# A change to a kernel

A Trainium2 kernel in raw Bass. Each change is traced through the code before it is run; then its result is given, and at the end why.

## The inputs

From the reference program:

~~~python
D_MODEL = 1024
BATCH = 1
SEQ = 256
DEPTH = 2
N_HEADS = 16
QK_NOPE_DIM = 64
QK_ROPE_DIM = 32
QK_DIM = QK_NOPE_DIM + QK_ROPE_DIM
V_HEAD_DIM = 64
Q_LORA_RANK = 384
KV_LORA_RANK = 256
ROPE_THETA = 10000.0
Q_BLOCK = 128
HYENA_WIDTH = 1024
HYENA_ORDER = 2
SHORT_CONV_WIDTH = 3
FILTER_EMB_DIM = 33
FILTER_HIDDEN = 64
DECAY_TARGET = 1e-2
FAST_DECAY_PCT = 0.3
SLOW_DECAY_PCT = 1.5
N_EXPERTS = 16
EC_CAPACITY_FACTOR = 2
EXPERT_FF = 1408
N_BRANCHES = 2
RMS_EPS = 1e-6
COL_Q = 0
COL_KV = COL_Q + Q_LORA_RANK
COL_KROPE = COL_KV + KV_LORA_RANK
COL_HYENA = COL_KROPE + QK_ROPE_DIM
COL_GATE = COL_HYENA + (HYENA_ORDER + 1) * HYENA_WIDTH
IN_COLS = COL_GATE + N_BRANCHES * D_MODEL
kernel_name = "hybrid_mla_hyena_ec_moe_encoder"
~~~

The reference program's inputs, by name, type and shape:

~~~text
x: float32 [1, 256, 1024]
norm1_w: float32 [2, 1024]
w_in: float32 [2, 1024, 5792]
q_a_norm_w: float32 [2, 384]
w_q_b: float32 [2, 384, 1536]
kv_a_norm_w: float32 [2, 256]
w_kv_b: float32 [2, 256, 2048]
q_norm_w: float32 [2, 96]
k_norm_w: float32 [2, 96]
short_conv_w: float32 [2, 3, 3072]
short_conv_b: float32 [2, 3072]
filt_w1: float32 [2, 33, 64]
filt_b1: float32 [2, 64]
filt_freq1: float32 [2, 64]
filt_w2: float32 [2, 64, 64]
filt_b2: float32 [2, 64]
filt_freq2: float32 [2, 64]
filt_w3: float32 [2, 64, 2048]
filt_skip: float32 [2, 2, 1024]
w_attn_branch: float32 [2, 1024, 1024]
w_hyena_branch: float32 [2, 1024, 1024]
w_out: float32 [2, 1024, 1024]
norm2_w: float32 [2, 1024]
router_w: float32 [2, 1024, 16]
expert_w_gate: float32 [2, 16, 1024, 1408]
expert_w_up: float32 [2, 16, 1024, 1408]
expert_w_down: float32 [2, 16, 1408, 1024]
~~~

## The kernel

This version passes the check below. Parts that the changes do not touch are left out, as marked.

~~~python
from contextlib import ExitStack
import concourse.bass as bass
from concourse import mybir
F32 = mybir.dt.float32
ALU = mybir.AluOpType
ACT = mybir.ActivationFunctionType
AX = mybir.AxisListType
ds = bass.ds
P = 128
D, S, DEPTH = 1024, 256, 2
SB, DB = S // P, D // P
NH, NOPE, ROPE, VD = 16, 64, 32, 64
# ... lines 13 to 17 left out
E, FF = 16, 1408
# ... lines 19 to 24 left out
NF_TILES = FF // P
# ... lines 26 to 28 left out
NF = 384
HW = 512
EPS = 1e-6
FREE = 1
X_FREE = 3
UNIT = DB * 512
NU, RING, RING_UNITS = 17, 5, 14
SLOT_AT = (0, 4096, 9984, 14080, 18176)
SLOT = DB * FF
M1AT = 8192
M2AT = M1AT + DB * LAT
IA = 6
# ... lines 41 to 47 stand in the diff
    return b // 4 % 3 * DB + b // 12 * 4 + b % 4
UNITS_IN_SLOT = [sum(unit_slot(n) == s for n in range(RING_UNITS)) for s in range(RING)]
C_ID = 0
C_COS = P
C_SIN = C_COS + SB * HALF
C_IOTA = C_SIN + SB * HALF
C_ONES = C_IOTA + P
# ... lines 55 to 63 stand in the diff
ROUND = 12582912.0
PI_BELOW = 3.1415925
# ... lines 66 to 74 left out
def build(nc, x, vecs, fvecs, qkw_in, consts_in, decay_in, w_lat, w_q_b, units_in,
          filt12, filt3, w_ga, w_gbu, w_down, out):
    with ExitStack() as ctx:
# ... lines 78 to 81 left out
        ring = sb("ring", 2 * SLOT)
        region = sb("region", 12 * 1024 + SPARE + DB * S + 3072)
        R = region[:, 0:12 * 1024]
        aT_t = region[:, 12 * 1024 + SPARE:12 * 1024 + SPARE + DB * S]
        W = region[:, 12 * 1024 + SPARE + DB * S:12 * 1024 + SPARE + DB * S + 3072]
        xt = sb("x", SB * D)
        xnT_t = sb("xnT", DB * S)
        uT_t = sb("uT", 24 * S)
        cst = sb("consts", C_N)
# ... lines 91 to 95 left out
        def bank(b, n=512, off=0, rows=P, row0=0):
            return ps_t[row0:row0 + rows, b, off:off + n]
        ident = cst[:, C_ID:C_ID + P]
        x3 = xt[:, :].rearrange("p (b d) -> p b d", b=SB)
        xnT = xnT_t[:, :].rearrange("p (i s) -> p i s", i=DB)
        xn2 = xnT_t[:, :].rearrange("p (b d) -> p b d", b=SB)
        uT = uT_t[:, :].rearrange("p (c s) -> p c s", s=S)
        aT = aT_t[:, :].rearrange("p (i s) -> p i s", s=S)
# ... lines 104 to 107 left out
        k4 = R[:, k0:2 * k0].rearrange("p (b h c) -> p b h c", b=SB, h=NH)
        v_t = R[:, 2 * k0:2 * k0 + SB * D].rearrange("p (b c) -> p b c", b=SB)
        w3 = R[:, 8192:8192 + 2048]
        w12 = R[0:64, 10240:10432]
        h2T = R[:, 10432:10432 + P]
        h1T = R[0:64, 10688:10688 + S]
        rr = R[0:64, 10944:10944 + 768]
# ... lines 115 to 131 stand in the diff
        rpA = uT_t[:, 3072:3584].rearrange("p (h t c) -> p h t c", h=NH, t=2)
        rpB = uT_t[:, 3584:4096].rearrange("p (h t c) -> p h t c", h=NH, t=2)
# ... lines 134 to 150 left out
        ones = cst[:, C_ONES:C_ONES + 1]
# ... lines 152 to 165 left out
        hsum, hinv, hskip = small[:, 288:304], small[:, 304:320], small[:, 320:336]
        krB = uT_t[:, 2600:2664].rearrange("p (b t c) -> p b t c", b=SB, t=2)
# ... lines 168 to 175 stand in the diff
            if n >= RING_UNITS:
                return R[:, (n - RING_UNITS) * UNIT:(n - RING_UNITS + 1) * UNIT]
            a = SLOT_AT[unit_slot(n)]
            return ring[:, a:a + UNIT]
        def unit8(n):
            return unit(n).rearrange("p (i c) -> p i c", i=DB)
# ... lines 182 to 186 left out
        wgbu = ring[:, 0:GBU]
        wu = [ring[:, SLOT - A_COLS + i * FF:SLOT - A_COLS + (i + 1) * FF] for i in range(DB)]
        wd = R[:, 0:NF_TILES * D].rearrange("p (r d) -> p r d", r=NF_TILES)
        names = """one_dve consts_in dft_in vec_in fvec_in qkw_in filt_in decay_in wqb_in wgbu_in wu_tail_in out_done
        norm1_rms r_dve r2_dve xT_psum xw_dve xw_act r_psum xnT_dve lat_psum lat_rms lat_ready latT_psum latT_dve latT_act
# ... lines 192 to 199 stand in the diff
        pick_dve xs_psum xs_dve gsel_dve gselT_psum gselT_act gate_a gate_done up_done sil_act hid_dve hT_psum hT_dve
# ... lines 201 to 210 left out
        def _(sp):
            for L in range(DEPTH):
                def unit_is_used(n):
                    if n == 0:
# ... lines 215 to 224 stand in the diff
                    for t in range(SB):
                        sp.dma_start(x3[:, t], x[0, t * P:(t + 1) * P]).then_inc(x_in[t], 16)
                else:
                    sp.wait_ge(s["post_dve"], L * 4 + FREE)
                    sp.dma_start(vec[:, :], vecs[L]).then_inc(s["vec_in"], 16)
                sp.wait_ge(s["up_done"], L * E + FREE)
                for k in range(2):
                    cols = slice(DB * LAT // 2 * k, DB * LAT // 2 * (k + 1))
                    sp.dma_start(ring[:, M1AT + cols.start:M1AT + cols.stop], w_lat[L, :, cols]).then_inc(wlat_in[k], 16)
                sp.dma_start(unit(1), units_in[L, 1]).then_inc(unit_in[unit_slot(1)], 16)
                sp.dma_start(m2, w_q_b[L].rearrange("(i p) c -> p i c", p=P)).then_inc(s["wqb_in"], 16)
                sp.dma_start(unit(0), units_in[L, 0]).then_inc(unit_in[unit_slot(0)], 16)
                sp.dma_start(qkw[:, :], qkw_in[ds(L, 1), :].to_broadcast([P, 2 * QK])).then_inc(s["qkw_in"], 16)
                if L == 0:
                    sp.dma_start(cst[:, C_F:C_N], consts_in[:, C_F:C_N]).then_inc(s["dft_in"], 16)
                sp.wait_ge(s["xs_dve"], L * NG + FREE)
                sp.dma_start(fvec[:, :], fvecs[L]).then_inc(s["fvec_in"], 16)
                def load_gate_a(e):
                    sp.dma_start(wg_a[e % 2], w_ga[L * E + e]).then_inc(wga_in[e % 2], 16)
                def load_gate_b_up(e):
                    sp.dma_start(wgbu, w_gbu[L * E + e]).then_inc(s["wgbu_in"], 16)
                def load_gate_b_up_first(k):
                    cols = (slice(0, SLOT_AT[2]), slice(SLOT_AT[2], GBU))[k]
                    sp.dma_start(wgbu[:, cols], w_gbu[L * E, :, cols]).then_inc(s["wgbu_in"], 16)
                def load_gate_b_up_last(e):
                    for cols, arrived in ((slice(0, A_COLS), "wgbu_in"), (slice(A_COLS, 2 * SLOT - A_COLS), "wu_tail_in")):
                        sp.dma_start(wgbu[:, cols], w_gbu[L * E + e, :, cols]).then_inc(s[arrived], 16)
                def load_down(e):
                    sp.dma_start(R[:, 0:NF_TILES * D], w_down[L * E + e]).then_inc(wd_in[0], 16)
                def load_down_block(e, b, arrived):
                    cols = slice(CT * D * b, CT * D * b + len(TILES[b]) * D)
                    sp.dma_start(R[:, cols], w_down[L * E + e, :, cols]).then_inc(arrived, 16)
                for n in range(2, RING_UNITS):
                    if n == 3:
                        sp.wait_ge(s["q_psum"], (L + 1) * 6)
                    if n >= RING:
                        unit_is_used(n - RING)
                    sp.dma_start(unit(n), units_in[L, n]).then_inc(unit_in[unit_slot(n)], 16)
                for k, (reader, count) in enumerate((("prod_dve", 2), ("prod_dve", 4), ("yf_dve", 4))):
                    sp.wait_ge(s[reader], L * 4 + count)
                    sp.dma_start(unit(RING_UNITS + k), units_in[L, RING_UNITS + k]).then_inc(late_in[k], 16)
                unit_is_used(9)
                unit_is_used(10)
# ... lines 268 to 273 stand in the diff
                for b in range(FB):
                    unit_is_used(RING_UNITS + b)
                    load_down_block(0, b, wd_in[0])
                sp.wait_ge(s["lgT_psum"], L + 1)
                sp.wait_ge(s["norm2_rms"], L + 1)
                load_gate_a(1)
                for e in range(1, E):
                    if e < E - 1:
                        sp.wait_ge(s["gate_a"], L * E + e)
                        load_gate_a(e + 1)
                    sp.wait_ge(s["up_done"], L * E + e + FREE)
                    (load_gate_b_up if e < E - 1 else load_gate_b_up_last)(e)
                    sp.wait_ge(s["o_psum"], L * E + e + FREE)
# ... lines 287 to 291 left out
            sp.wait_ge(s["x_dve"], DEPTH * E * 4 + X_FREE)
            sp.dma_start(out.rearrange("a (b p) d -> p (a b) d", p=P), x3).then_inc(s["out_done"], 16)
            sp.wait_ge(s["out_done"], 16)
        @block.gpsimd
        def _(pool):
            for L in range(DEPTH):
# ... lines 298 to 309 left out
                pool.drain()
# ... lines 311 to 318 left out
                for it in range(4):
# ... lines 320 to 325 stand in the diff
            tp = nc.tensor.transpose
# ... lines 327 to 331 left out
            for n in ("gate_done", "up_done", "o_psum"):
                pe.sem_inc(s[n], FREE)
            for L in range(DEPTH):
# ... lines 335 to 402 left out
                for g in range(6):
# ... lines 404 to 410 left out
                    if g == 1:
                        pe.wait_ge(s["consts_in"], 16)
                        pe.wait_ge(s["sin_act"], 2 * L + 1)
                        mm(bank(7, S), w12[:, 64:64 + P], h1T, start=True, stop=True).then_inc(s["filt_psum"], 1)
                unit_arrived(L, 0)
                for g in range(8):
# ... lines 417 to 421 left out
                    for i in range(KVB):
                        m = mm(bank((3 + g % 6) % 7), latT[:, QB + i, t * P:(t + 1) * P], wkv[:, i, c * 512:(c + 1) * 512],
# ... lines 424 to 441 stand in the diff
                for _ in range(6):
# ... lines 443 to 445 left out
                for h in range(NH + 1):
# ... lines 447 to 474 left out
                    if h >= 1:
                        pe.wait_ge(s["pT_dve"], L * NH + g + 1)
                        if g % 2 == 1:
                            if g >= 3:
                                pe.wait_ge(s["oT_act"], L * (NH // 2) + g // 2)
                            for kb in range(SB):
                                for hd in (g - 1, g):
                                    m = mm(bank(7, S, rows=VD, row0=VD * (hd % 2)), v_t[:, kb, hd * VD:(hd + 1) * VD],
                                           pT_t[:, hd % 2, kb], start=kb == 0, stop=kb == SB - 1)
                            m.then_inc(s["pv_psum"], 1)
                next_gates()
                pe.wait_ge(s["conv_dve"], (L + 1) * 24)
                pe.wait_ge(s["oT_act"], (L + 1) * (NH // 2))
                def filter_time(it):
# ... lines 489 to 587 stand in the diff
                        pe.wait_ge(s["xmid_dve"], L * 4 + 2 * c + t + 1)
                        for b in (2 * c, 2 * c + 1):
                            for i in (2 * b, 2 * b + 1):
                                m = tp(bank(b, P, i % 2 * S + t * P), x3[:, t, i * P:(i + 1) * P], ident)
                            if t == 1:
                                m.then_inc(s["xn2T_psum"], 1)
                pe.wait_ge(s["merged_dve"], L * 8 + 7)
                for c in range(2):
                    n = 15 + c
                    unit_arrived(L, n)
                    for t in range(SB):
                        if c and t:
                            x_transposed(0)
                        for k in range(DB):
                            if c == 0 and t == 0 and k == DB - 1:
                                pe.wait_ge(s["merged_dve"], (L + 1) * 8)
# ... lines 604 to 702 left out
        def _(act):
            af = nc.scalar.activation
# ... lines 705 to 717 left out
            for L in range(DEPTH):
# ... lines 719 to 757 left out
                for g in range(6):
# ... lines 759 to 761 left out
                    af(q_t[:, t, c * 512:(c + 1) * 512], bank((3 + g) % 7), ACT.Copy).then_inc(s["q_act"], 1)
# ... lines 763 to 767 left out
                for t in range(SB):
                    act.wait_ge(s["kv_dve"], L * 8 + 4 * t + 2)
                    af(ksq[:, t], k4[:, t, :, 0:NOPE], ACT.Square).then_inc(s["ksq_act"], 1)
                act.dma_start(decay, decay_in).then_inc(s["decay_in"], 16)
                act.wait_ge(s["qkss_dve"], L + 1)
                af(rqk[:, :], ssqk[:, :], ACT.Sqrt, bias=eps, scale=1.0 / QK).then_inc(s["qkrms_act"], 1)
# ... lines 774 to 776 left out
                for h in range(NH + 1):
                    if h < NH:
                        act.wait_ge(s["qkT_psum"], L * NH + h + 1)
                        af(qkT[0:QK, h % 2], bank(2, rows=QK), ACT.Copy).then_inc(s["qkT_act"], 1)
# ... lines 781 to 787 left out
                    if h >= 1 and h % 2 == 0:
                        g = h - 1
                        act.wait_ge(s["pv_psum"], L * (NH // 2) + g // 2 + 1)
                        af(aT[:, g // 2], bank(7, S), ACT.Copy).then_inc(s["oT_act"], 1)
# ... lines 792 to 831 stand in the diff
                        af(W[:, t * HW:(t + 1) * HW], x3[:, t, c * HW:(c + 1) * HW], ACT.Square,
                           accum_out=(n2, n2b)[c][:, t:t + 1])
                    act.drain()
# ... lines 835 to 857 left out
                with act.Fori(0, E) as e:
                    n = L * E + e
                    act.wait_ge(s["gate_done"], n + 1 + FREE)
# ... lines 861 to 869 left out
        def _(dve):
            tt, ts, stt = nc.vector.tensor_tensor, nc.vector.tensor_scalar, nc.vector.scalar_tensor_tensor
            recip, copy, reduce = nc.vector.reciprocal, nc.vector.tensor_copy, nc.vector.tensor_reduce
# ... lines 873 to 908 left out
            for L in range(DEPTH):
# ... lines 910 to 984 left out
                for t in range(SB):
# ... lines 986 to 1001 left out
                    dve.drain()
# ... lines 1003 to 1006 left out
                for h in range(NH + 1):
                    g = h - 1
                    if h >= 1:
# ... lines 1010 to 1012 left out
                        dve.drain()
# ... lines 1014 to 1023 left out
                    if h >= 1:
                        dve.wait_ge(s["pT_psum"], L * NH + g + 1)
                        copy(W[:, 1024 + 512 * (g % 2):1536 + 512 * (g % 2)], bank(5 + g % 2)).then_inc(s["pT_dve"], 1)
                    if h < NH - 1:
                        conv(L, next(blocks))
# ... lines 1029 to 1082 stand in the diff
                        dve.wait_ge(s["y_psum"], L * 8 + 2 * it + jj + 1)
# ... lines 1084 to 1091 stand in the diff
                            m = stt(uT[:, b0 + r], uT[:, b0 + r], hinv[:, k:k + 1], uT[:, 8 * (n + 1) + b0 + r],
                                    ALU.mult, ALU.mult)
# ... lines 1094 to 1110 stand in the diff
                    c, t = k // 2, k % 2
                    dve.wait_ge(s["wout_psum"], L * 4 + k + 1)
                    xc = x3[:, t, c * 512:(c + 1) * 512]
                    tt(xc, xc, bank(4 + k), ALU.add).then_inc(s["xmid_dve"], 1)
# ... lines 1115 to 1123 left out
                copy(lgT, bank(4, S)).then_inc(s["lgT_dve"], 1)
# ... lines 1125 to 1127 left out
                dve.drain()
                tt(lmax[:, 0:2], lmax[:, 0:2], n2[:, 0:2], ALU.mult).then_inc(s["lmax_dve"], 1)
                dve.wait_ge(s["lexp_act"], L + 1)
                recip(lmax[:, 2:4], lmax[:, 2:4])
                dve.drain()
# ... lines 1133 to 1137 left out
                dve.drain()
# ... lines 1139 to 1151 left out
                with dve.Fori(0, NG) as g:
# ... lines 1153 to 1164 left out
                    for q in range(GROUP):
# ... lines 1166 to 1171 left out
                        dve.wait_ge(s["sil_act"], n + 1 + FREE)
                        dve.wait_ge(s["up_done"], n + 1 + FREE)
                        tt(hid_e[:, 0:2 * P], sil[:, 0:2 * P], bank(3, 2 * P), ALU.mult)
                        tt(hid_e[0:ROWS_LAST, 2 * P:FT], sil[0:ROWS_LAST, 2 * P:FT],
                           bank(3, P, 2 * P, rows=ROWS_LAST), ALU.mult).then_inc(s["hid_dve"], 1)
                        dve.wait_ge(s["hT_psum"], n + 1)
                        copy(hT[:, 0:2 * P + ROWS_LAST], bank(5, 2 * P + ROWS_LAST)).then_inc(s["hT_dve"], 1)
                        dve.wait_ge(s["o_psum"], n + 1 + FREE)
                        copy(o_sb[:, 512:1024], bank(1)).then_inc(s["o_dve"], 1)
                        for k in range(4):
                            t, c = k // 2, k % 2
                            dve.wait_ge(s["y2_psum"], n * 4 + k + 1)
                            xc = x3[:, t, c * 512:(c + 1) * 512]
# ... lines 1185 to 1201 stand in the diff
    for at, tab in ((C_COS, np.cos(ang)), (C_SIN, np.sin(ang))):
        c[:, at:at + SB * HALF] = tab.reshape(SB, P, HALF).transpose(1, 0, 2).reshape(P, -1)
    c[:, C_IOTA:C_IOTA + P] = np.arange(P)[None] % CAP + 1
    c[:, C_ONES] = 1.0
    pos = np.arange(S, dtype=f32)
    tm = pos / f32(S)
# ... lines 1208 to 1221 stand in the diff
    import numpy as np
    from concourse.bass_utils import run_bass_kernel_spmd
    a = {k: np.asarray(v) for k, v in inputs.items()}
    def cols(v):
        return v.reshape(DEPTH, -1, P).transpose(0, 2, 1)
# ... lines 1227 to 1240 left out
    w_in = k_major(a["w_in"])
    kv0, rope0, hy0 = QR, QR + KVR, QR + KVR + ROPE
    gate0 = hy0 + 3 * D
    w_lat = np.concatenate([w_in[..., 0:QR], w_in[..., rope0:hy0], w_in[..., kv0:rope0]], 3).reshape(DEPTH, P, -1)
    w_kv = k_major(a["w_kv_b"]).reshape(DEPTH, P, KVB, NH, 2, NOPE).transpose(0, 1, 2, 4, 3, 5)
    units = [w_kv.reshape(DEPTH, P, UNIT)]
    def half(w, c0):
        return w[..., c0:c0 + HW].reshape(DEPTH, P, UNIT)
    w_a, w_h, w_o = k_major(a["w_attn_branch"]), k_major(a["w_hyena_branch"]), k_major(a["w_out"])
# ... lines 1250 to 1256 stand in the diff
    filt12[:, :, 64:128] = a["filt_w2"]
    consts, decay = constants()
    w_gate, w_up = (k_major_experts(a[w], range(DB)) for w in ("expert_w_gate", "expert_w_up"))
    feed = {
        "x_in": a["x"], "vecs": vecs, "fvecs": fvecs, "qkw": qkw, "consts": consts, "decay": decay,
        "w_lat": w_lat, "w_q_b": a["w_q_b"], "units": np.stack(units, 1), "filt12": filt12,
# ... lines 1263 to 1268 left out
    for name, v in feed.items():
        v = np.ascontiguousarray(v)
        arrays[name + "_dram"] = v
        args.append(nc.dram_tensor(name + "_dram", v.shape, mybir.dt.from_np(v.dtype), kind="ExternalInput").ap())
    args.append(nc.dram_tensor("out_dram", (1, S, D), F32, kind="ExternalOutput").ap())
# ... lines 1274 to 1276 left out
~~~

## The check

Each version is built for the chip and then run in the instruction-level simulator with its race detector on. The run must end, and the outputs must be finite and agree with the reference within bounds. A version can fail by a data race, a semaphore race, a deadlock, NaN or inf, wrong values, a read of memory that it has not written, or a refusal by the build. The simulator fills memory that was never written with NaN and refuses most reads of bytes that still belong to an earlier tile.

## Change 1, to the kernel above

~~~diff
--- before.py
+++ after.py
@@ -41,7 +41,7 @@
 UP_TAIL = IA - (DB - IA)
 A_COLS = IA * FF
 GBU = 2 * SLOT - A_COLS
-SPARE = NF_TILES * D + A_COLS - 12 * 1024 - DB * S - 3072 + 256
+SPARE = NF_TILES * D + A_COLS - 12 * 1024 - DB * S - 3072 + 1280
 def unit_slot(n):
     return (n + 4) % RING
 def uT_block(b):
@@ -55,9 +55,10 @@
 C_EPS = C_ONES + 1
 C_SUM = C_EPS + 1
 C_F = C_SUM + E
-C_IF = C_F + SB * NF
-C_FEAT = C_IF + 3 * S
+C_IF = C_F + NF
+C_FEAT = C_IF + 4 * P
 C_N = C_FEAT + S
+NK = NF // 4
 KSC = QR + KVR
 TWO_PI = 6.283185307179586
 TWO_PI_PARTS = (6.28125, 0.0019350051879882812, 3.0199159795074593e-07)
@@ -115,17 +116,16 @@
         habs = R[:, 10688:11712]
         spec = R[:, 0:8192].rearrange("p (n b c) -> p n b c", n=2, b=4)
         z_t = R[:, 8192:10240].rearrange("p (h b c) -> p h b c", h=2, b=SB)
-        prod = R[:, 10240:12288].rearrange("p (k c) -> p k c", k=4)
+        ab = R[0:NK, 10240:12288].rearrange("p (k c) -> p k c", k=4)
         lat = W[:, 0:SB * LAT].rearrange("p (b c) -> p b c", b=SB)
         latT = W[:, SB * LAT:SB * LAT + 5 * S].rearrange("p (i s) -> p i s", s=S)
         p_t = W[:, 0:1024].rearrange("p (t b k) -> p t b k", t=2, b=SB)
         pT_t = W[:, 1024:2048].rearrange("p (t b k) -> p t b k", t=2, b=SB)
         qkT = W[:, 2048:3072].rearrange("p (t c) -> p t c", t=2)
         decay = region[:, 12 * 1024:12 * 1024 + 2048].rearrange("p (b c) -> p b c", b=SB)
-        hflt = W[:, 2048:3072].rearrange("p (b c) -> p b c", b=SB)
-        yT_t = W[:, 0:1536].rearrange("p (b c) -> p b c", b=3)
-        prod2 = W[:, 1536:3072].rearrange("p (b c) -> p b c", b=3)
-        sg = W[:, 0:1024].rearrange("p (t c) -> p t c", t=2)
+        hflt = W[:, 0:2048].rearrange("p (h b c) -> p h b c", h=2, b=SB)
+        terms = W[0:NK, 0:2048].rearrange("p (k c) -> p k c", k=4)
+        yf = region[0:NK, 12 * 1024:12 * 1024 + 2048].rearrange("p (k c) -> p k c", k=4)
         gm_t = W[:, 1024:2048].rearrange("p (t c) -> p t c", t=2)
         qsq = uT_t[:, 3072:6144].rearrange("p (b h c) -> p b h c", b=SB, h=NH)
         ksq = aT_t[:, :].rearrange("p (b h c) -> p b h c", b=SB, h=NH)
@@ -168,8 +168,9 @@
         qsq_rows = uT_t[:, 3072:6144].rearrange("p (r c) -> p r c", c=QK)
         ksq_rows = aT_t[:, :].rearrange("p (r c) -> p r c", c=NOPE)
         pos_flat = uT_t[:, 5440:5440 + SB * E]
-        sg_early = [ring[:, M1AT + i * 512:M1AT + (i + 1) * 512] for i in range(3)]
-        sg_early.append(region[:, 12 * 1024 + 2048:12 * 1024 + 2560])
+        sg = [ring[:, M1AT + i * 512:M1AT + (i + 1) * 512] for i in range(3)]
+        sg += [region[:, 12 * 1024 + 2048 + i * 512:12 * 1024 + 2560 + i * 512] for i in range(3)]
+        sg += [W[:, 2048 + i * 512:2560 + i * 512] for i in range(2)]
         m1 = ring[:, M1AT:M2AT].rearrange("p (i c) -> p i c", i=DB)
         m2 = ring[:, M2AT:M2AT + QB * NH * QK].rearrange("p (i c) -> p i c", i=QB)
         def unit(n):
@@ -192,8 +193,8 @@
         filt_psum arg_dve sin_act q_psum q_act kv_psum kv_dve ksq_act qkss_dve qkrms_act qw_pool kw_pool rqk_dve qkr_pool qkw_scaled qk_ready
         proj_psum conv_act conv_dve
         qkT_psum qkT_act score_psum max_dve exp_act p_dve pT_psum pT_dve pv_psum oT_act
-        f3_psum h_dve habs_act habs_pool dft_psum hsum_psum spec_dve swap_act
-        zT_psum z_act zf_psum prod_dve shift_act yf_dve y_psum post_dve
+        f3_psum h_dve habs_act habs_pool dft_psum hsum_psum hodd_act spec_dve
+        zT_psum z_act zf_psum odd_act b_dve b_pool prod_dve yf_dve y_psum post_dve
         gate_psum branch_psum sig_act merged_dve
         wout_psum xmid_dve norm2_rms xn2_act xn2T_psum xn2T_dve xn2T_act lgT_psum lgT_dve lg_psum lmax_dve lexp_act
         aff_dve affT_psum pos_dve pos_psum
@@ -215,10 +216,10 @@
                         sp.wait_ge(s["kv_psum"], (L + 1) * 8)
                     elif n < 7:
                         sp.wait_ge(s["proj_psum"], L * 24 + 4 * n)
-                    elif n < 15 and (n - 7) % 4 < 2:
-                        sp.wait_ge(s["gate_psum"], L * 8 + (4 if n < 11 else 8))
+                    elif n < 11:
+                        sp.wait_ge(s["gate_psum"], L * 8 + (4 if n < 9 else 8))
                     elif n < 15:
-                        sp.wait_ge(s["branch_psum"], L * 8 + (4 if n < 11 else 8))
+                        sp.wait_ge(s["branch_psum"], L * 8 + (4 if n < 13 else 8))
                     else:
                         sp.wait_ge(s["wout_psum"], L * 4 + 2 * (n - 14))
                 if L == 0:
@@ -268,6 +269,7 @@
                 load_gate_a(0)
                 unit_is_used(11)
                 unit_is_used(12)
+                sp.wait_ge(s["merged_dve"], L * 8 + 3)
                 load_gate_b_up_first(0)
                 unit_is_used(13)
                 load_gate_b_up_first(1)
@@ -320,6 +322,14 @@
                     pool.wait_ge(s["habs_act"], L * 4 + it + 1)
                     nc.gpsimd.tensor_tensor(habs[:, 0:HW], habs[:, 0:HW], habs[:, HW:2 * HW],
                                             ALU.add).then_inc(s["habs_pool"], 1)
+                for it in range(4):
+                    n, c = it // 2, it % 2
+                    hb = [spec[0:NK, n, 2 + f, c * HW:(c + 1) * HW] for f in range(2)]
+                    for f in range(2):
+                        pool.wait_ge(s["b_dve"], L * 8 + 2 * it + f + 1)
+                        nc.gpsimd.tensor_tensor(terms[:, 2 + f], ab[:, 2 + f], hb[f], ALU.mult)
+                        m = nc.gpsimd.tensor_tensor(ab[:, 2 + f], ab[:, 2 + f], hb[1 - f], ALU.mult)
+                    m.then_inc(s["b_pool"], 1)
         @block.tensor
         def _(pe):
             mm = nc.tensor.matmul
@@ -424,18 +434,18 @@
                                start=i == 0, stop=i == KVB - 1)
                     m.then_inc(s["kv_psum"], 1)
                 pe.wait_ge(s["kv_dve"], (L + 1) * 8)
-                gates = iter([(i, g) for i in range(4) for g in range(2)])
+                gates = iter([(i, g) for i in range(DB) for g in range(2)])
                 def next_gates():
                     i, g = next(gates)
-                    if i == 0:
-                        n = 7 + g
+                    if i % 4 == 0:
+                        n = 7 + 2 * (i // 4) + g
                         unit_arrived(L, n)
-                    elif i >= 2 and g == 0:
+                    if i >= 2 and g == 0:
                         pe.wait_ge(s["sig_act"], L * 8 + i)
                     gate_product(i, g, bank(7 if i else 2, S, g * S))
                 def gate_product(i, g, dst):
                     for k in range(DB):
-                        m = mm(dst, unit8(7 + 4 * (i // 4) + g)[:, k, i % 4 * P:(i % 4 + 1) * P], xnT[:, k],
+                        m = mm(dst, unit8(7 + 2 * (i // 4) + g)[:, k, i % 4 * P:(i % 4 + 1) * P], xnT[:, k],
                                start=k == 0, stop=k == DB - 1)
                     if g == 1:
                         m.then_inc(s["gate_psum"], 1)
@@ -489,99 +499,111 @@
                     n, c = it // 2, it % 2
                     if it == 0:
                         pe.wait_ge(s["sin_act"], 2 * L + 2)
-                    if it == 1:
-                        pe.wait_ge(s["sig_act"], L * 8 + 1)
-                    if it >= 2:
-                        pe.wait_ge(s["h_dve"], L * 4 + it - 1)
+                    else:
+                        pe.wait_ge(s["h_dve"], L * 4 + it)
                     for t in range(SB):
                         k = slice(64 * t, 64 * (t + 1))
-                        m = mm(bank(2 * (it % 2) + t), h2T[k], w3[k, n * D + c * HW:n * D + (c + 1) * HW],
-                               start=True, stop=True)
+                        m = mm(bank(t), h2T[k], w3[k, n * D + c * HW:n * D + (c + 1) * HW], start=True, stop=True)
                     m.then_inc(s["f3_psum"], 1)
+                def basis(par, f):
+                    a = C_F + (2 * par + f) * NK
+                    return cst[:, a:a + NK]
+                def filter_spectrum(it):
+                    pe.wait_ge(s["h_dve"], L * 4 + it + 1)
+                    for f in range(2):
+                        if it >= 1:
+                            pe.wait_ge(s["spec_dve"], L * 12 + 3 * (it - 1) + f + 1)
+                        for par in range(2):
+                            m = mm(bank(3 + 2 * f + par, rows=NK), basis(par, f), hflt[:, it % 2, par], start=True, stop=True)
+                        m.then_inc(s["dft_psum"], 1)
+                def filter_sum(it):
+                    pe.wait_ge(s["habs_pool"], L * 4 + it + 1)
+                    if it == 0:
+                        pe.wait_ge(s["sig_act"], L * 8 + 1)
+                    else:
+                        pe.wait_ge(s["spec_dve"], L * 12 + 3 * it)
+                    for j in range(4):
+                        m = mm(bank(2, 1, j), habs[:, j * P:(j + 1) * P], ones, start=True, stop=True)
+                    m.then_inc(s["hsum_psum"], 1)
                 def z_transposed(it):
                     n, c = it // 2, it % 2
-                    if it >= 2:
-                        pe.wait_ge(s["post_dve"], L * 4 + it - 1 + FREE)
+                    if it == 0:
+                        pe.wait_ge(s["h_dve"], (L + 1) * 4)
                     if it >= 1:
                         pe.wait_ge(s["z_act"], L * 4 + it)
-                    for t in range(SB):
+                    if it >= 2:
+                        pe.wait_ge(s["b_dve"], L * 8 + 2 * it)
+                        pe.wait_ge(s["post_dve"], L * 4 + it - 1 + FREE)
+                    for par in range(2):
                         for j in range(4):
-                            m = tp(bank(t, P, j * P), uT[:, 4 * c + j, t * P:(t + 1) * P], ident)
+                            m = tp(bank(par, P, j * P), uT[:, 4 * c + j, par::2], ident)
                     m.then_inc(s["zT_psum"], 1)
+                def to_spectrum(it):
+                    n, c = it // 2, it % 2
+                    pe.wait_ge(s["z_act"], L * 4 + max(it + 1, 2))
+                    if it == 0:
+                        pe.wait_ge(s["spec_dve"], (L + 1) * 12)
+                    else:
+                        pe.wait_ge(s["b_dve"], L * 8 + 2 * it)
+                    for f in range(2):
+                        for par in range(2):
+                            m = mm(bank(2 * f + par, rows=NK), basis(par, f), z_t[:, c, par], start=True, stop=True)
+                        m.then_inc(s["zf_psum"], 1)
+                def from_spectrum(it):
+                    pe.wait_ge(s["yf_dve"], L * 4 + it + 1)
+                    if it >= 1:
+                        pe.wait_ge(s["post_dve"], L * 4 + it - 1 + FREE + 1)
+                    for j in range(4):
+                        for par in range(2):
+                            for f in range(2):
+                                a = C_IF + (2 * par + f) * P
+                                m = mm(bank(5 + j // 2, P, (j % 2) * S + par * P), yf[:, 2 * par + f, j * P:(j + 1) * P],
+                                       cst[0:NK, a:a + P], start=f == 0, stop=f == 1)
+                        if j % 2:
+                            m.then_inc(s["y_psum"], 1)
+                def more_gates(count):
+                    for _ in range(count):
+                        next_gates()
                 filter_time(0)
                 for it in range(4):
                     if it < 3:
                         filter_time(it + 1)
-                    pe.wait_ge(s["h_dve"], L * 4 + it + 1)
-                    if it >= 1:
-                        banks_read = L * 16 + 4 * (it - 1)
-                    for k, f in enumerate((2, 0, 1)):
-                        if it >= 1:
-                            pe.wait_ge(s["spec_dve"], banks_read + k + 1)
-                        for t in range(SB):
-                            m = mm(bank(5 + f), cst[:, C_F + t * NF + f * P:C_F + t * NF + (f + 1) * P],
-                                   hflt[:, t], start=t == 0, stop=t == SB - 1)
-                        m.then_inc(s["dft_psum"], 1)
-                    if it == 3:
+                    filter_spectrum(it)
+                    if it < 3:
+                        more_gates(1)
+                    else:
                         z_transposed(0)
-                    pe.wait_ge(s["habs_pool"], L * 4 + it + 1)
-                    if it >= 1:
-                        pe.wait_ge(s["spec_dve"], banks_read + 4)
-                    for j in range(4):
-                        m = mm(bank(4, 1, j), habs[:, j * P:(j + 1) * P], ones, start=True, stop=True)
-                    m.then_inc(s["hsum_psum"], 1)
-                def to_spectrum(it):
-                    if it >= 1:
-                        z_transposed(it)
-                    n, c = it // 2, it % 2
-                    if it >= 1:
-                        next_gates()
-                    pe.wait_ge(s["z_act"], L * 4 + it + 1)
-                    if it >= 1:
-                        pe.wait_ge(s["prod_dve"], L * 4 + it)
-                    for f in range(3):
-                        if it == 0 and f == 2:
-                            pe.wait_ge(s["spec_dve"], (L + 1) * 16)
-                        for t in range(SB):
-                            m = mm(bank(2 + f), cst[:, C_F + t * NF + f * P:C_F + t * NF + (f + 1) * P],
-                                   z_t[:, c, t], start=t == 0, stop=t == SB - 1)
-                        m.then_inc(s["zf_psum"], 1)
-                def from_spectrum(it):
-                    pe.wait_ge(s["yf_dve"], L * 4 + it + 1)
-                    if it >= 1:
-                        pe.wait_ge(s["post_dve"], L * 4 + it + FREE)
-                    for j in range(4):
-                        for f in range(3):
-                            m = mm(bank(5 + j // 2, S, (j % 2) * S), yT_t[:, f, j * P:(j + 1) * P],
-                                   cst[:, C_IF + f * S:C_IF + (f + 1) * S], start=f == 0, stop=f == 2)
-                        if j % 2:
-                            m.then_inc(s["y_psum"], 1)
+                    filter_sum(it)
+                z_transposed(1)
+                more_gates(1)
                 to_spectrum(0)
-                for it in range(4):
-                    if it < 3:
-                        to_spectrum(it + 1)
-                    from_spectrum(it)
-                    if it < 3:
-                        next_gates()
+                more_gates(2)
+                to_spectrum(1)
+                from_spectrum(0)
+                more_gates(3)
+                z_transposed(2)
+                from_spectrum(1)
+                to_spectrum(2)
+                more_gates(1)
+                z_transposed(3)
+                to_spectrum(3)
+                more_gates(1)
+                from_spectrum(2)
+                more_gates(3)
+                from_spectrum(3)
                 for i in range(DB):
                     c, j = i // 4, i % 4
-                    for g in range(0 if i >= 4 else 2, 4):
-                        n = 7 + 4 * c + g
+                    for g in range(2):
+                        n = 11 + 2 * c + g
                         if j == 0:
                             unit_arrived(L, n)
-                        if g == 0 and i >= 6:
-                            pe.wait_ge(s["sig_act"], L * 8 + i - 1)
-                        if g == 2 and i >= 2:
+                        if g == 0 and i >= 2:
                             pe.wait_ge(s["merged_dve"], L * 8 + i - 1)
-                        if g == 3 and i == 0:
+                        if g == 1 and i == 0:
                             pe.wait_ge(s["post_dve"], (L + 1) * 4 + FREE)
-                        dst = bank(2 * (i % 2) + g // 2, S, (g % 2) * S)
-                        if g < 2:
-                            gate_product(i, g, dst)
-                            continue
                         for k in range(DB):
-                            m = mm(dst, unit8(n)[:, k, j * P:(j + 1) * P], (aT if g == 2 else uT)[:, k],
-                                   start=k == 0, stop=k == DB - 1)
+                            m = mm(bank(2 * (i % 2) + 1, S, g * S), unit8(n)[:, k, j * P:(j + 1) * P],
+                                   (uT if g else aT)[:, k], start=k == 0, stop=k == DB - 1)
                     m.then_inc(s["branch_psum"], 1)
                 def x_transposed(c):
                     for t in range(SB):
@@ -792,40 +814,52 @@
                 def sigmoids(i, dst, b):
                     act.wait_ge(s["gate_psum"], L * 8 + i + 1)
                     af(dst, bank(b), ACT.Sigmoid).then_inc(s["sig_act"], 1)
-                sigmoids(0, sg_early[0], 2)
+                sigmoids(0, sg[0], 2)
                 def abs_h(it):
                     act.wait_ge(s["h_dve"], L * 4 + it + 1)
                     if it >= 1:
                         act.wait_ge(s["hsum_psum"], L * 4 + it)
-                    af(habs, W[:, 2048:3072], ACT.Abs).then_inc(s["habs_act"], 1)
-                abs_h(0)
-                for it in range(4):
-                    n, c = it // 2, it % 2
-                    if it < 3:
-                        abs_h(it + 1)
-                    act.wait_ge(s["spec_dve"], L * 16 + 4 * it + 1)
-                    cs = slice(c * HW, (c + 1) * HW)
-                    af(spec[0:64, n, 3, cs], spec[64:128, n, 2, cs], ACT.Copy)
-                    af(spec[64:128, n, 3, cs], spec[0:64, n, 2, cs], ACT.Copy).then_inc(s["swap_act"], 1)
+                    af(habs, W[:, 1024 * (it % 2):1024 * (it % 2 + 1)], ACT.Abs).then_inc(s["habs_act"], 1)
                 def z_out(it):
                     act.wait_ge(s["zT_psum"], L * 4 + it + 1)
-                    for t in range(SB):
-                        m = af(z_t[:, it % 2, t], bank(t), ACT.Copy)
+                    for par in range(2):
+                        m = af(z_t[:, it % 2, par], bank(par), ACT.Copy)
                     m.then_inc(s["z_act"], 1)
+                def odd_filter(it):
+                    n, c = it // 2, it % 2
+                    for f in range(2):
+                        act.wait_ge(s["dft_psum"], L * 8 + 2 * it + f + 1)
+                        af(spec[0:NK, n, 2 + f, c * HW:(c + 1) * HW], bank(4 + 2 * f, rows=NK),
+                           ACT.Copy).then_inc(s["hodd_act"], 1)
+                def odd_z(it):
+                    if it >= 1:
+                        act.wait_ge(s["prod_dve"], L * 4 + it)
+                    for f in range(2):
+                        act.wait_ge(s["zf_psum"], L * 8 + 2 * it + f + 1)
+                        af(ab[:, 2 + f], bank(2 * f + 1, rows=NK), ACT.Copy).then_inc(s["odd_act"], 1)
+                abs_h(0)
+                odd_filter(0)
+                abs_h(1)
+                odd_filter(1)
+                sigmoids(1, sg[1], 7)
+                abs_h(2)
+                odd_filter(2)
+                abs_h(3)
+                odd_filter(3)
                 z_out(0)
                 z_out(1)
-                for it in range(4):
-                    if it >= 2:
-                        z_out(it)
-                    act.wait_ge(s["prod_dve"], L * 4 + it + 1)
-                    af(prod2[0:64, 2], prod2[64:128, 0], ACT.Copy)
-                    af(prod2[64:128, 2], prod2[0:64, 1], ACT.Copy).then_inc(s["shift_act"], 1)
-                    if it >= 1:
-                        sigmoids(it, sg_early[it], 7)
-                for i in range(4, DB):
-                    if i >= 6:
-                        act.wait_ge(s["merged_dve"], L * 8 + i - 1)
-                    sigmoids(i, sg[:, i % 2], 2 * (i % 2))
+                sigmoids(2, sg[2], 7)
+                odd_z(0)
+                sigmoids(3, sg[3], 7)
+                odd_z(1)
+                sigmoids(4, sg[4], 7)
+                z_out(2)
+                odd_z(2)
+                sigmoids(5, sg[5], 7)
+                z_out(3)
+                odd_z(3)
+                for i in range(6, DB):
+                    sigmoids(i, sg[i], 7)
                 def squares(c):
                     act.wait_ge(s["xmid_dve"], L * 4 + 2 * c + 2)
                     for t in range(SB):
@@ -1029,54 +1063,59 @@
                 def decayed(it):
                     if it == 0:
                         dve.wait_ge(s["decay_in"], 16 * (L + 1))
-                    else:
-                        dve.wait_ge(s["dft_psum"], L * 12 + 3 * it)
-                        dve.wait_ge(s["habs_act"], L * 4 + it)
+                    if it >= 2:
+                        dve.wait_ge(s["dft_psum"], L * 8 + 2 * (it - 1))
+                        dve.wait_ge(s["habs_act"], L * 4 + it - 1)
                     dve.wait_ge(s["f3_psum"], L * 4 + it + 1)
                     c = it % 2
                     for t in range(SB):
-                        m = tt(hflt[:, t], bank(2 * (it % 2) + t), decay[:, t, c * HW:(c + 1) * HW], ALU.mult)
+                        m = tt(hflt[:, it % 2, t], bank(t), decay[:, t, c * HW:(c + 1) * HW], ALU.mult)
                     m.then_inc(s["h_dve"], 1)
                 decayed(0)
                 for it in range(4):
                     n, c = it // 2, it % 2
                     cs = slice(c * HW, (c + 1) * HW)
-                    for k, f in enumerate((2, 0, 1)):
-                        if k == 2 and it < 3:
-                            decayed(it + 1)
-                        dve.wait_ge(s["dft_psum"], L * 12 + 3 * it + k + 1)
-                        copy(spec[:, n, f, cs], bank(5 + f)).then_inc(s["spec_dve"], 1)
+                    if it < 3:
+                        decayed(it + 1)
+                    for f in range(2):
+                        dve.wait_ge(s["hodd_act"], L * 8 + 2 * it + f + 1)
+                        even, odd = bank(3 + 2 * f, rows=NK), spec[0:NK, n, 2 + f, cs]
+                        tt(spec[0:NK, n, f, cs], even, odd, ALU.add)
+                        tt(odd, even, odd, ALU.subtract).then_inc(s["spec_dve"], 1)
                     dve.wait_ge(s["hsum_psum"], L * 4 + it + 1)
                     k = n * DB + 4 * c
-                    copy(hsum[:, k:k + 4], bank(4, 4)).then_inc(s["spec_dve"], 1)
+                    copy(hsum[:, k:k + 4], bank(2, 4)).then_inc(s["spec_dve"], 1)
                     dve.drain()
                     recip(hinv[:, k:k + 4], hsum[:, k:k + 4])
                     tt(hskip[:, k:k + 4], hsum[:, k:k + 4], vec[:, V_SKIP + k:V_SKIP + k + 4], ALU.mult)
                     dve.drain()
                 def products(it):
                     n, c = it // 2, it % 2
-                    cs = slice(c * HW, (c + 1) * HW)
+                    ha = [spec[0:NK, n, f, c * HW:(c + 1) * HW] for f in range(2)]
                     dve.drain()
-                    dve.wait_ge(s["zf_psum"], L * 12 + 3 * it + 1)
-                    dve.wait_ge(s["swap_act"], L * 4 + it + 1)
-                    sp_ = [spec[:, n, f, cs] for f in range(4)]
-                    tt(prod[:, 0], bank(2), sp_[0], ALU.mult)
-                    tt(prod[:, 2], bank(2), sp_[1], ALU.mult)
-                    dve.wait_ge(s["zf_psum"], L * 12 + 3 * it + 2)
-                    tt(prod[:, 1], bank(3), sp_[1], ALU.mult)
-                    tt(prod[:, 3], bank(3), sp_[0], ALU.mult)
-                    dve.wait_ge(s["zf_psum"], L * 12 + 3 * it + 3)
-                    tt(prod2[:, 0], bank(4), sp_[2], ALU.mult)
-                    tt(prod2[:, 1], bank(4), sp_[3], ALU.mult).then_inc(s["prod_dve"], 1)
+                    for f in range(2):
+                        dve.wait_ge(s["odd_act"], L * 8 + 2 * it + f + 1)
+                        even, odd = bank(2 * f, rows=NK), ab[:, 2 + f]
+                        tt(ab[:, f], even, odd, ALU.add)
+                        tt(odd, even, odd, ALU.subtract).then_inc(s["b_dve"], 1)
+                    dve.drain()
+                    for f in range(2):
+                        tt(terms[:, f], ab[:, f], ha[f], ALU.mult)
+                        tt(ab[:, f], ab[:, f], ha[1 - f], ALU.mult)
+                    dve.drain()
+                    tt(terms[:, 0], terms[:, 0], terms[:, 1], ALU.subtract)
+                    tt(terms[:, 1], ab[:, 0], ab[:, 1], ALU.add)
+                    dve.wait_ge(s["b_pool"], L * 4 + it + 1)
+                    tt(terms[:, 2], terms[:, 2], terms[:, 3], ALU.subtract)
+                    tt(terms[:, 3], ab[:, 2], ab[:, 3], ALU.add).then_inc(s["prod_dve"], 1)
                 def spectrum(it):
                     dve.drain()
                     if it >= 1:
                         dve.wait_ge(s["y_psum"], L * 8 + 2 * it)
-                    tt(yT_t[:, 0], prod[:, 0], prod[:, 1], ALU.subtract)
-                    tt(yT_t[:, 1], prod[:, 2], prod[:, 3], ALU.add)
-                    dve.wait_ge(s["shift_act"], L * 4 + it + 1)
-                    tt(yT_t[0:64, 2], prod2[0:64, 0], prod2[0:64, 2], ALU.subtract)
-                    tt(yT_t[64:128, 2], prod2[64:128, 1], prod2[64:128, 2], ALU.add).then_inc(s["yf_dve"], 1)
+                    for par, op in enumerate((ALU.add, ALU.subtract)):
+                        tt(yf[:, 2 * par], terms[:, 0], terms[:, 2], op)
+                        m = tt(yf[:, 2 * par + 1], terms[:, 1], terms[:, 3], op)
+                    m.then_inc(s["yf_dve"], 1)
                 def gate_z(it):
                     n, c = it // 2, it % 2
                     for jj in range(2):
@@ -1084,8 +1123,9 @@
                         b0 = 4 * c + 2 * jj
                         for r in range(2):
                             k = n * DB + b0 + r
-                            stt(uT[:, b0 + r], uT[:, b0 + r], hskip[:, k:k + 1], bank(5 + jj, S, r * S),
-                                ALU.mult, ALU.add)
+                            in_time = uT[:, b0 + r].rearrange("p (m two) -> p m two", two=2)
+                            stt(in_time, in_time, hskip[:, k:k + 1],
+                                bank(5 + jj, S, r * S).rearrange("p (two m) -> p m two", two=2), ALU.mult, ALU.add)
                         dve.drain()
                         for r in range(2):
                             k = n * DB + b0 + r
@@ -1094,17 +1134,21 @@
                     m.then_inc(s["post_dve"], 1)
                 products(0)
                 spectrum(0)
-                for it in range(4):
-                    if it < 3:
-                        products(it + 1)
-                    gate_z(it)
-                    if it < 3:
-                        spectrum(it + 1)
+                products(1)
+                gate_z(0)
+                spectrum(1)
+                gate_z(1)
+                products(2)
+                spectrum(2)
+                products(3)
+                gate_z(2)
+                spectrum(3)
+                gate_z(3)
                 for i in range(DB):
                     dve.wait_ge(s["sig_act"], L * 8 + i + 1)
                     dve.wait_ge(s["branch_psum"], L * 8 + i + 1)
                     gm = gm_t[:, i % 2]
-                    tt(gm, sg[:, i % 2] if i >= 4 else sg_early[i], bank(2 * (i % 2) + 1), ALU.mult)
+                    tt(gm, sg[i], bank(2 * (i % 2) + 1), ALU.mult)
                     dve.drain()
                     tt(mT[:, i], gm[:, 0:S], gm[:, S:2 * S], ALU.add).then_inc(s["merged_dve"], 1)
                 for k in range(4):
@@ -1185,17 +1229,19 @@
                             tt(xc, xc, bank(6 + k % 2), ALU.add).then_inc(s["x_dve"], 1)
 def constants():
     import numpy as np
-    k = np.arange(NF // 2)[:, None]
-    th = np.pi * (2 * k + 1) / NF
-    f = th * np.arange(S)[None, :]
-    g = th * (np.arange(S)[None, :] + S // 2)
-    cf, sf, ci, si = np.cos(f), -np.sin(f), 2 / NF * np.cos(g), -2 / NF * np.sin(g)
-    fwd = np.concatenate([cf[:P], sf[:P], cf[P:], sf[P:]])
-    inv = np.concatenate([ci[:P], si[:P], ci[P:], si[P:]])
+    th = np.pi * (2 * np.arange(NK)[:, None] + 1) / NF
+    t = np.arange(S)[None, :]
+    half_order = np.concatenate([np.arange(0, S, 2), np.arange(1, S, 2)])
+    fwd = np.concatenate([np.cos(th * t), -np.sin(th * t)])
+    g = th * (t + S // 2)
+    ci, si = 2 / NF * np.cos(g), -2 / NF * np.sin(g)
     c = np.zeros((P, C_N), np.float32)
     c[:, C_ID:C_ID + P] = np.eye(P)
-    c[:, C_F:C_F + SB * NF] = fwd.T.reshape(SB, P, NF).transpose(1, 0, 2).reshape(P, -1)
-    c[:, C_IF:C_IF + 3 * S] = inv.reshape(3, P, S).transpose(1, 0, 2).reshape(P, -1)
+    for par in range(2):
+        c[:, C_F + 2 * NK * par:C_F + 2 * NK * (par + 1)] = fwd.T[par::2]
+        for f, basis in enumerate((ci, si)):
+            at = C_IF + (2 * par + f) * P
+            c[0:NK, at:at + P] = basis[:, par::2]
     f32 = np.float32
     inv_freq = f32(10000.0) ** (-np.arange(0, ROPE, 2, dtype=f32) / f32(ROPE))
     ang = (np.arange(S, dtype=f32)[:, None] * inv_freq[None]).astype(f32)
@@ -1208,14 +1254,14 @@
     bands = 16
     w = f32(2.0 * np.pi) * tm[:, None] * np.linspace(1e-4, bands - 1, bands, dtype=f32)[None]
     feats = np.concatenate([tm[:, None], np.cos(w), np.sin(w)], -1)
-    c[0:33, C_FEAT:C_FEAT + S] = feats.T
+    c[0:33, C_FEAT:C_FEAT + S] = feats.T[:, half_order]
     c[:, C_EPS] = EPS
     c[:, C_SUM:C_SUM + E] = np.arange(P)[:, None] % EP == np.arange(E)[None]
     tau = np.abs(pos - S // 2) / f32(S // 2)
     low, high = np.log(1e-2) / 1.5, np.log(1e-2) / 0.3
     delta = np.abs(np.linspace(low, high, D, dtype=f32))
     decay = np.exp(-tau[:, None] * delta[None]).astype(f32)
-    decay = np.ascontiguousarray(decay.reshape(SB, P, D).transpose(1, 0, 2))
+    decay = np.ascontiguousarray(decay[half_order].reshape(SB, P, D).transpose(1, 0, 2))
     return c, decay
 def kernel(**inputs):
     import concourse.bacc as bacc
@@ -1250,7 +1296,9 @@
     for c in range(2):
         units += [half(w_in, hy0 + p * D + c * HW) for p in range(3)]
     for c in range(2):
-        units += [half(w_in, gate0 + c * HW), half(w_in, gate0 + D + c * HW), half(w_a, c * HW), half(w_h, c * HW)]
+        units += [half(w_in, gate0 + c * HW), half(w_in, gate0 + D + c * HW)]
+    for c in range(2):
+        units += [half(w_a, c * HW), half(w_h, c * HW)]
     units += [half(w_o, 0), half(w_o, HW)]
     filt12 = np.zeros((DEPTH, 64, 192), np.float32)
     filt12[:, 0:33, 0:64] = a["filt_w1"]
~~~

### Trace

1. Hunks in order.
- SPARE grows by 1024 columns.
- C_IF, C_FEAT and C_N shrink; NK = 96.
- New views: `ab`, `hflt` (W 0:2048), `terms` (W 0:2048), `yf` (over `decay`).
- `sg` becomes eight buffers: three in ring, three in region, two in W.
- Semaphores: swap_act and shift_act go; hodd_act, odd_act, b_dve and b_pool come.
- Sync: `unit_is_used` is remapped, and a wait on merged_dve is added.
- Pool: four rounds of products.
- Tensor: gates run for eight i; the filter, z, inverse and branch loops are rewritten.
- Scalar: new order with `odd_filter`, `odd_z` and sigmoids on bank 7.
- Vector: `decayed`, `products`, `spectrum` and `gate_z` are rewritten.
- Host: constants split by parity, features and decay in `half_order`, units reordered.

2. Space. `region` gains 1024 columns; constants go from 768+768 to 384+512, losing 640. The net is 384 columns, 1536 bytes per partition. Several allocations are left out, so no total can be formed. SPARE = 11264+8448-12288-2048-3072+1280 = 3584. `decay` takes 2048 of it and sg[3..5] take 1536, ending exactly where aT starts.

3. Is the algebra right? th(191-k) = pi - th(k). With E and O the even and odd time sums, X(th) = E+O and E-O is the conjugate of X(pi-th). Both filter and z form sum and difference, so the B product is the conjugate of the mirrored product. The inverse at t+128 has sign (-1)^t because 128 is even, so even outputs use A+B and odd ones A-B. `enumerate((ALU.add, ALU.subtract))` does that. Wrapped terms 384..510 land on 0..126, below the 128 used. The values are right.

4. Complex terms. Vector: terms0 = a0*h0, ab0 = a0*h1, terms1 = a1*h1, ab1 = a1*h0; real is the difference, imaginary the sum. Pool does the same with `hb[f]` and `hb[1 - f]`; each in-place write comes after the other product has read. Pool operands are all SBUF, partitions 0..95, and each core uses only its own partitions.

5. Layouts. `fwd.T[par::2]` is [128,192] at C_F+192*par, matching `basis`. Inverse [96,128] sits at C_IF+(2*par+f)*128; 4*P columns suffice. Filter time order follows `feats.T[:, half_order]` and `decay[half_order]`, so block t holds parity t. z uses `uT[:, 4 * c + j, par::2]`, 128 columns. Output at (j%2)*S+par*P is read as "(two m) -> p m two" against uT's "(m two)". They agree. Each inverse pair starts and stops before the next start, so clearing has_written bits harms no open group.

6. Filter loop by hand.
- it=0: banks 0,1 are written; `decayed(0)` sets h_dve=1; filter_time(1) waits for 1. Spectrum goes to banks 3..6, sum to bank 2 after sig_act 1 (gate 0 was in bank 2).
- it=1: filter_time(2) waits h_dve 2; spectrum waits spec_dve 1 then 2; sum waits 3. `decayed(2)` reuses hflt half 0 after dft_psum 2 and habs_act 1: both readers are covered.
- it=3: spectrum waits 7 and 8, sum waits 9. Vector's `decayed(3)` needs dft 4 and habs 2, which Tensor and Scalar reach earlier.
- Does hflt hit live attention data in W 0:2048? `decayed(0)` waits f3_psum, which follows the last PV matmul in Tensor order, and the Trainium skill's tensor engine page says matmuls complete in order.

7. z phase banks. z_transposed(0) waits h_dve 4, so banks 0,1 are free. to_spectrum(0) waits z_act 2 and spec_dve 12, freeing banks 0..3. to_spectrum(1) waits b_dve 2; each b_dve follows Scalar's odd copy through odd_act. z_transposed(2) waits z_act 2, b_dve 4, post_dve 1+FREE; z_transposed(3) waits 3, 6 and 2+FREE. to_spectrum(2) and (3) wait z_act 3 and 4, so the transposes in banks 0,1 are read. Vector reads bank 2f while Scalar reads 2f+1: different banks. Banks 5,6: from_spectrum(it) waits post_dve it+FREE, meaning gate_z(it-1) has read them.

8. Gates count. In-phase calls are 3+1+2+3+1+1+3 = 14, against 3+3 = 6 before for a total of 8. Two therefore lie outside, one printed and one in left-out lines, giving 16. Each i>=2 with g=0 waits sig_act i, protecting bank 7. Unit 7+2*(i//4)+g matches the host order.

9. Cycle between queues? Scalar runs z0, z1, sig2, odd0, sig3, odd1, sig4, z2, odd2, sig5, z3, odd3, sig6, sig7.
- Tensor finishes gate 2 before to_spectrum(0), and gate 3 before to_spectrum(1).
- The next three products want sig 4 and then sig 5; odd1 needs prod_dve 1 and zf 4, both reachable.
- z_transposed(2) wants gate_z(0), which follows products(1); y_psum 2 exists.
- to_spectrum(2) wants z_act 3, whose Scalar predecessors are satisfied.
- to_spectrum(3) wants z3 after sig5; gate 5's second half precedes it.
- The last gates want sig 7, meaning sig6 after odd3, with prod_dve 3 and zf 8 met.
- from_spectrum(3) wants yf 4 and gate_z(2), whose y_psum 6 came from from_spectrum(2). No cycle.

10. Buffer reuse. `ab` overlies habs and h2T: odd_z(0) waits zf_psum, after filter_sum(3) on Tensor. z_t overlies w3, read by filter_time(3) before zT_psum. `yf` overlies decay, whose last reader is Vector's own `decayed(3)`; rewriting yf waits y_psum 2*it. odd_z(it) waits prod_dve it, itself after b_pool it. Pool rewrites terms2,3 only after b_dve of this trip, later on Vector than spectrum(it-1). Read-after-write pairs on Vector have `dve.drain()` between.

11. DMA reuse. Unit 14 lands on R 0:4096, filter n=0, after prod_dve 2, which includes Pool. Unit 15 follows prod_dve 4; unit 16 follows yf_dve 4, after z_t and ab are dead. Units 12 and 13 wait gate_psum 4, the last use of 7 and 8. Overwriting units 9 and 10 waits gate_psum 8; 11 and 12 branch 4; 13 and 14 branch 8. load_gate_b_up_first(0) writes ring 0:9984 over sg[0..2] at 8192:9728; the added `sp.wait_ge(s["merged_dve"], L * 8 + 3)` covers all three. The place of wg_a is left out.

12. Branches. Banks 1 and 3 alternate; i>=2 waits merged_dve i-1. First use follows yf 4, so odd_z(3) has read. Bank 7 for the output product is reached after merged_dve 8, beyond sigmoid 7. sg[6..7] in W 2048:3072 miss terms and gm_t. Where mT lies is left out; its line is not changed.

13. Weighing. No race, cycle or wrong index emerged. The riskiest new access is the weight load over sg[0..2], closed by the merged_dve wait; next is Pool's shared `terms`, closed by b_dve and b_pool. Remaining doubt is the unprinted space total and left-out aliases. The forecast is a pass.

Verdict before the run: it passes the check (chance of passing: 85 in 100).

### Result

The version failed with a data race.

~~~text
RaceCondition: Single-core race (core 0)
WRITE(region) without proper synchronization with prior op READ(region) which is DVE instruction #249, but this WRITE is only synchronized with DVE instructions through #248.
Prior Instruction I-5992 : DVE TensorTensor out=[dt.float32@region_set+17920:[[20992, 96], [1, 512]]] in=[dt.float32@region_set+17920:[[20992, 96], [1, 512]], dt.float32@region_set+18432:[[20992, 96], [1, 512]]] op=AluOpType.subtract 
Current Instruction I-5993 : DVE TensorTensor out=[dt.float32@region_set+18432:[[20992, 96], [1, 512]]] in=[dt.float32@region_set+10240:[[20992, 96], [1, 512]], dt.float32@region_set+10752:[[20992, 96], [1, 512]]] op=AluOpType.add 
~~~

## Trying a fix

Both instructions of the message are Vector's. `W` starts at region column 17920, so I-5992 is `tt(terms[:, 0], terms[:, 0], terms[:, 1], ALU.subtract)`, which reads columns 18432 to 18943. I-5993 is the next line, `tt(terms[:, 1], ab[:, 0], ab[:, 1], ALU.add)`, which overwrites them. The drain above both covers only #248, while the read is #249. The rewritten `products` introduced this write-after-read. The same slip follows: `terms[:, 2]` is computed from `terms[:, 3]`, and the next line overwrites `terms[:, 3]`. Step 10 of the trace looked at read-after-write pairs there. A repair must put completion of both subtractions before either addition. Grouping the subtractions first lets one drain serve both, without another buffer.

~~~diff
--- before.py
+++ after.py
@@ -1105,7 +1105,8 @@
                     dve.drain()
                     tt(terms[:, 0], terms[:, 0], terms[:, 1], ALU.subtract)
-                    tt(terms[:, 1], ab[:, 0], ab[:, 1], ALU.add)
                     dve.wait_ge(s["b_pool"], L * 4 + it + 1)
                     tt(terms[:, 2], terms[:, 2], terms[:, 3], ALU.subtract)
+                    dve.drain()
+                    tt(terms[:, 1], ab[:, 0], ab[:, 1], ALU.add)
                     tt(terms[:, 3], ab[:, 2], ab[:, 3], ALU.add).then_inc(s["prod_dve"], 1)
                 def spectrum(it):
~~~

The drain completes the reads of `terms[:, 1]` and `terms[:, 3]` before their overwrites. Each sum still uses the same operands, and `prod_dve` stays on the last write, so counts and space do not change. Waiting for `b_pool` earlier adds no cycle, because Pool needs only the two `b_dve` increments already issued. A later race in the rewritten hyena phase or in unprinted aliases could have been hidden; the printed buffer orders make that less likely than a pass. Chance of passing: 85 in 100.

The patched version passed the check.

The run confirms that one drain after both subtractions and before both additions passes the check; the patched version was not run on a chip. This cures the fault, since each overwrite now follows completion of the read. The try's sentence that a repair "must put completion of both subtractions before either addition" asks too much: each addition needs only the subtraction that reads the bytes it overwrites, so a drain after each subtraction would also order both pairs. The shared drain gives up the chance to start the `terms[:, 1]` addition before the `b_pool` wait. The pair on `terms[:, 3]` was mended unreported, so no run proves that part alone.

## Why change 1 failed

The rule comes from the message: a Vector write to bytes that only an earlier Vector instruction reads needs a drain after that read, or a wait that covers its completion; queue order is not accepted. The replaced code wrote its combined results to `yT_t`, apart from its operands in `prod` and `prod2`, and `products` began with `dve.drain()` before rewriting those.

Harm on a chip is not settled. The Trainium skill's VectorE page measures stale data for same-engine read-after-write and says that an instruction that is not held starts earlier; it is no measurement of this write-after-read.

The trace in hindsight. Step 10 fell short: "Read-after-write pairs on Vector have `dve.drain()` between." In the rewritten hyena phase the printed code bears that sentence out, but the step never checks a Vector write that follows a Vector read within `products`. Step 13's "No race, cycle or wrong index emerged" and its choice of the riskiest accesses carry the same gap. Step 4 listed which products feed the real and imaginary parts but never placed the four combining lines side by side, where both overwrites show.

Step 4's statement that "each in-place write comes after the other product has read" also rested on issue order. Pairs such as `tt(terms[:, f], ab[:, f], ha[f], ALU.mult)` then `tt(ab[:, f], ab[:, f], ha[1 - f], ALU.mult)` stay in the patched version, which passes. The likely difference is that the second instruction itself reads the bytes it writes; no message states this.

To carry over. When a rewrite reuses scratch slots between adjacent Vector instructions, list each instruction's output against the inputs of those before it back to the last drain, or to a wait that covers their completion (the `b_pool` wait, on Pool's work, does not cover the `terms[:, 0]` subtraction), and look for an output that overwrites bytes that only an earlier instruction reads.
